# mLSTM phase: the state-update weight moves from the values onto the keys, the GpSimd product goes away, and the Vector engine's per-pair schedule is reordered

A Trainium2 kernel in raw Bass, reviewed for correctness before it was run.

## The reference

~~~python
import jax, jax.numpy as jnp
from jax import lax
import numpy as np
D_MODEL = 1024
BATCH = 1
SEQ = 512
DEPTH = 2
DEC_BATCH = 1
DEC_SEQ = 64
PAST_LEN = 1024
CHUNK = 64
MIX = D_MODEL
A_HEADS = 8
A_KV_HEADS = 2
A_HEAD_DIM = (MIX // 2) // A_HEADS
WINDOW = 128
WINDOW_CHUNKS = WINDOW // CHUNK
ROPE_THETA = 500000.0
ROPE_DIM = A_HEAD_DIM // 4
M_HEADS = 4
M_HEAD_DIM = (MIX // 2) // M_HEADS
D_FF = 4 * D_MODEL
NORM_EPS = 1e-6
NEG = -1e30
A_Q = A_HEADS * A_HEAD_DIM
A_KV = A_KV_HEADS * A_HEAD_DIM
M_W = M_HEADS * M_HEAD_DIM
IN_COLS = A_Q + 2 * A_KV + 4 * M_W + 2 * M_HEADS
kernel_name = 'hymba_mlstm_swa_sink_streaming_step'
def rmsnorm(x, g):
    xf = x.astype(jnp.float32)
    r = lax.rsqrt(jnp.mean(xf * xf, axis=-1, keepdims=True) + NORM_EPS)
    return (xf * r * g.astype(jnp.float32)).astype(x.dtype)
def partial_rotary(x, pos):
    half = ROPE_DIM // 2
    inv = ROPE_THETA ** (-(jnp.arange(half, dtype=jnp.float32) * 2.0 / ROPE_DIM))
    ang = pos[:, None] * inv[None, :]
    cos = jnp.cos(ang)[None, :, None, :]
    sin = jnp.sin(ang)[None, :, None, :]
    xf = x.astype(jnp.float32)
    x1 = xf[..., :half]
    x2 = xf[..., half:ROPE_DIM]
    out = jnp.concatenate([x1 * cos - x2 * sin, x2 * cos + x1 * sin, xf[..., ROPE_DIM:]], axis=-1)
    return out.astype(x.dtype)
def sink_attention(q, k, v, valid, sink):
    B, N, Lq, H, d = q.shape
    G = k.shape[3]
    R = H // G
    qf = q.astype(jnp.float32).reshape(B, N, Lq, G, R, d)
    s = jnp.einsum('bnqgrd,bnkgd->bngrqk', qf, k.astype(jnp.float32)) * (d ** -0.5)
    s = jnp.where(valid[None, :, None, None, None, :], s, NEG)
    sk = sink.astype(jnp.float32).reshape(1, 1, G, R, 1, 1)
    mx = jnp.maximum(jnp.max(s, axis=-1, keepdims=True), sk)
    p = jnp.exp(s - mx)
    p = p / (jnp.sum(p, axis=-1, keepdims=True) + jnp.exp(sk - mx))
    o = jnp.einsum('bngrqk,bnkgd->bnqgrd', p, v.astype(jnp.float32))
    return o.reshape(B, N, Lq, H * d)
def banded_prompt_attention(q, k, v, sink):
    B, T, H, d = q.shape
    NC = T // CHUNK
    P = WINDOW_CHUNKS * CHUNK
    pad = ((0, 0), (P, 0), (0, 0), (0, 0))
    kc = jnp.pad(k, pad).reshape(B, NC + WINDOW_CHUNKS, CHUNK, A_KV_HEADS, d)
    vc = jnp.pad(v, pad).reshape(B, NC + WINDOW_CHUNKS, CHUNK, A_KV_HEADS, d)
    kb = jnp.concatenate([kc[:, j:j + NC] for j in range(WINDOW_CHUNKS + 1)], axis=2)
    vb = jnp.concatenate([vc[:, j:j + NC] for j in range(WINDOW_CHUNKS + 1)], axis=2)
    key_pos = (jnp.arange(NC)[:, None] - WINDOW_CHUNKS) * CHUNK + jnp.arange((WINDOW_CHUNKS + 1) * CHUNK)[None, :]
    valid = key_pos >= 0
    o = sink_attention(q.reshape(B, NC, CHUNK, H, d), kb, vb, valid, sink)
    return o.reshape(B, T, H * d)
def sample_attention(q, k_new, v_new, k_cache, v_cache, sink):
    B, S, H, d = q.shape
    kk = jnp.concatenate([k_cache.astype(k_new.dtype), k_new], axis=1)[:, None]
    vv = jnp.concatenate([v_cache.astype(v_new.dtype), v_new], axis=1)[:, None]
    valid = jnp.ones((1, kk.shape[2]), dtype=bool)
    o = sink_attention(q[:, None], kk, vv, valid, sink)
    return o.reshape(B, S, H * d)
def mlstm_chunkwise(q, k, v, ig, lf, C0, n0, m0, L):
    B, T, H, d = q.shape
    NC = T // L
    def blk(a):
        return a.astype(jnp.float32).reshape(B, NC, L, H, d).transpose(1, 0, 3, 2, 4)
    def gblk(a):
        return a.astype(jnp.float32).reshape(B, NC, L, H).transpose(1, 0, 3, 2)
    causal = jnp.tril(jnp.ones((L, L), dtype=bool))
    def step(carry, xs):
        C, n, m = carry
        qc, kc, vc, ic, fc = xs
        b = jnp.cumsum(fc, axis=-1)
        D = b[..., :, None] - b[..., None, :] + ic[..., None, :]
        D = jnp.where(causal, D, NEG)
        inter = b + m[..., None]
        mt = jnp.maximum(inter, jnp.max(D, axis=-1))
        S = jnp.einsum('bhtd,bhsd->bhts', qc, kc) * jnp.exp(D - mt[..., None])
        w_inter = jnp.exp(inter - mt)
        num = jnp.einsum('bhts,bhsd->bhtd', S, vc) + w_inter[..., None] * jnp.einsum('bhvk,bhtk->bhtv', C, qc)
        den = jnp.sum(S, axis=-1) + w_inter * jnp.einsum('bhk,bhtk->bht', n, qc)
        h = num / jnp.maximum(jnp.abs(den), jnp.exp(-mt))[..., None]
        mL = mt[..., -1]
        ws = jnp.exp(b[..., -1:] - b + ic - mL[..., None])
        decay = jnp.exp(b[..., -1] + m - mL)
        C_new = decay[..., None, None] * C + jnp.einsum('bhs,bhsv,bhsk->bhvk', ws, vc, kc)
        n_new = decay[..., None] * n + jnp.einsum('bhs,bhsk->bhk', ws, kc)
        return (C_new, n_new, mL), h
    carry0 = (C0.astype(jnp.float32), n0.astype(jnp.float32), m0.astype(jnp.float32))
    (C, n, m), hs = lax.scan(step, carry0, (blk(q), blk(k), blk(v), gblk(ig), gblk(lf)))
    h = hs.transpose(1, 0, 3, 2, 4).reshape(B, T, H, d)
    return h, C, n, m
def layer(x, pos, C0, n0, m0, k_cache, v_cache, chunk_len,
          g1, w_in, gate_b, sink, mnorm_g, w_out, g2, w_up, w_down):
    B, T, _ = x.shape
    h = rmsnorm(x, g1)
    z = h @ w_in
    sizes = [A_Q, A_KV, A_KV, M_W, M_W, M_W, M_W, M_HEADS]
    idx = [int(s) for s in np.cumsum(sizes)]
    aq, ak, av, mq, mk, mv, mo, mi, mf = jnp.split(z, idx, axis=-1)
    aq = partial_rotary(aq.reshape(B, T, A_HEADS, A_HEAD_DIM), pos)
    ak = partial_rotary(ak.reshape(B, T, A_KV_HEADS, A_HEAD_DIM), pos)
    av = av.reshape(B, T, A_KV_HEADS, A_HEAD_DIM)
    if k_cache is None:
        attn = banded_prompt_attention(aq, ak, av, sink)
        k_rows = ak[:, -WINDOW:]
        v_rows = av[:, -WINDOW:]
    else:
        attn = sample_attention(aq, ak, av, k_cache, v_cache, sink)
        k_rows = ak
        v_rows = av
    gb = gate_b.astype(jnp.float32)
    ig = mi.astype(jnp.float32) + gb[:M_HEADS]
    lf = jax.nn.log_sigmoid(mf.astype(jnp.float32) + gb[M_HEADS:])
    hm, C, n, m = mlstm_chunkwise(
        mq.reshape(B, T, M_HEADS, M_HEAD_DIM),
        mk.reshape(B, T, M_HEADS, M_HEAD_DIM) * (M_HEAD_DIM ** -0.5),
        mv.reshape(B, T, M_HEADS, M_HEAD_DIM),
        ig, lf, C0, n0, m0, chunk_len)
    hm = rmsnorm(hm, mnorm_g.reshape(M_HEADS, M_HEAD_DIM)).reshape(B, T, M_W)
    hm = hm * jax.nn.sigmoid(mo.astype(jnp.float32))
    mix = jnp.concatenate([attn.astype(x.dtype), hm.astype(x.dtype)], axis=-1)
    x = x + mix @ w_out
    u = rmsnorm(x, g2) @ w_up
    x = x + jnp.square(jax.nn.relu(u)) @ w_down
    return x, k_rows, v_rows, C, n, m
def setup_inputs(seed: int = 0) -> dict:
    key = jax.random.key(seed)
    ks = jax.random.split(key, 20)
    f32 = jnp.float32
    nrm = lambda k, s: jax.random.normal(k, s, dtype=f32)
    gate_b = jnp.concatenate([
        0.1 * nrm(ks[9], (DEPTH, M_HEADS)),
        jnp.linspace(3.0, 6.0, M_HEADS, dtype=f32)[None, :] + 0.1 * nrm(ks[10], (DEPTH, M_HEADS))], axis=-1)
    return {
        'x_prompt': nrm(ks[0], (BATCH, SEQ, D_MODEL)),
        'x_sample': nrm(ks[1], (DEC_BATCH, DEC_SEQ, D_MODEL)),
        'cache_k': nrm(ks[2], (DEPTH, DEC_BATCH, WINDOW, A_KV_HEADS, A_HEAD_DIM)),
        'cache_v': nrm(ks[3], (DEPTH, DEC_BATCH, WINDOW, A_KV_HEADS, A_HEAD_DIM)),
        'state_C': 0.1 * nrm(ks[4], (DEPTH, DEC_BATCH, M_HEADS, M_HEAD_DIM, M_HEAD_DIM)),
        'state_n': 0.1 * nrm(ks[5], (DEPTH, DEC_BATCH, M_HEADS, M_HEAD_DIM)),
        'state_m': 0.5 * nrm(ks[6], (DEPTH, DEC_BATCH, M_HEADS)),
        'norm1_g': 1.0 + 0.02 * nrm(ks[7], (DEPTH, D_MODEL)),
        'w_in': nrm(ks[8], (DEPTH, D_MODEL, IN_COLS)) * D_MODEL ** -0.5,
        'gate_b': gate_b,
        'attn_sink': 0.5 * nrm(ks[11], (DEPTH, A_HEADS)),
        'mnorm_g': 1.0 + 0.02 * nrm(ks[12], (DEPTH, M_W)),
        'w_out': nrm(ks[13], (DEPTH, MIX, D_MODEL)) * MIX ** -0.5,
        'norm2_g': 1.0 + 0.02 * nrm(ks[14], (DEPTH, D_MODEL)),
        'w_up': nrm(ks[15], (DEPTH, D_MODEL, D_FF)) * D_MODEL ** -0.5,
        'w_down': nrm(ks[16], (DEPTH, D_FF, D_MODEL)) * D_FF ** -0.5,
        'final_g': 1.0 + 0.02 * nrm(ks[17], (D_MODEL,)),
    }
def reference(x_prompt, x_sample, cache_k, cache_v, state_C, state_n, state_m,
              norm1_g, w_in, gate_b, attn_sink, mnorm_g, w_out, norm2_g, w_up, w_down, final_g):
    Bp, T, _ = x_prompt.shape
    Bs, S, _ = x_sample.shape
    pos_p = jnp.arange(T, dtype=jnp.float32)
    pos_s = jnp.arange(S, dtype=jnp.float32) + float(PAST_LEN)
    zC = jnp.zeros((Bp, M_HEADS, M_HEAD_DIM, M_HEAD_DIM), jnp.float32)
    zn = jnp.zeros((Bp, M_HEADS, M_HEAD_DIM), jnp.float32)
    zm = jnp.zeros((Bp, M_HEADS), jnp.float32)
    yp, ys = x_prompt, x_sample
    pk, pv, pC, pn, pm = [], [], [], [], []
    sk, sv, sC, sn, sm = [], [], [], [], []
    for l in range(DEPTH):
        w = (norm1_g[l], w_in[l], gate_b[l], attn_sink[l], mnorm_g[l], w_out[l], norm2_g[l], w_up[l], w_down[l])
        yp, k_r, v_r, C, n, m = layer(yp, pos_p, zC, zn, zm, None, None, CHUNK, *w)
        pk.append(k_r); pv.append(v_r); pC.append(C); pn.append(n); pm.append(m)
        ys, k_r, v_r, C, n, m = layer(ys, pos_s, state_C[l], state_n[l], state_m[l], cache_k[l], cache_v[l], S, *w)
        sk.append(k_r); sv.append(v_r); sC.append(C); sn.append(n); sm.append(m)
    y_prompt = rmsnorm(yp, final_g)
    y_sample = rmsnorm(ys, final_g)
    return (y_prompt, y_sample,
            jnp.stack(pk), jnp.stack(pv), jnp.stack(pC), jnp.stack(pn), jnp.stack(pm),
            jnp.stack(sk), jnp.stack(sv), jnp.stack(sC), jnp.stack(sn), jnp.stack(sm))
_drawn_inputs = setup_inputs
def setup_inputs(seed=0):
    import zlib
    import numpy as np
    out = dict(_drawn_inputs(seed))
    spreads = {}
    factors = {'attn_sink': 8.0, 'mnorm_g': 5.29, 'final_g': 8.245, 'norm2_g': 2.972}
    for name, (base, spread) in spreads.items():
        noise = np.random.default_rng([zlib.crc32(name.encode()), seed]).standard_normal(out[name].shape)
        drawn = base * np.exp(spread * noise) if base else spread * noise
        out[name] = __import__('jax').numpy.asarray(drawn.astype(out[name].dtype))
    for name, factor in factors.items():
        out[name] = (out[name] * factor).astype(out[name].dtype)
    return out
~~~

## The kernel before

This version passed the check below.

Parts that the change does not touch are left out, as marked.

~~~python
from contextlib import ExitStack
import concourse.bass as bass
from concourse import mybir
F32 = mybir.dt.float32
F32R = mybir.dt.float32r
ALU = mybir.AluOpType
ACT = mybir.ActivationFunctionType
AX = mybir.AxisListType
P = 128
DM = 1024
KT = DM // P
SEQ, DEC = 512, 64
T = SEQ + DEC
HALF = T // 2
DEPTH = 2
L = 64
NC = T // L
SAMPLE = NC - 1
NP = (NC + 1) // 2
WIN = 128
AH, AG, AD = 8, 2, 64
AJ = AH // AG
MH, MD = 4, 128
AQ, AKV, MW = AH * AD, AG * AD, MH * MD
COL_K, COL_V = AQ, AQ + AKV
COL_MQ = AQ + 2 * AKV
COL_MK, COL_MV, COL_MO = COL_MQ + MW, COL_MQ + 2 * MW, COL_MQ + 3 * MW
COL_GATE = COL_MQ + 4 * MW
GATE_AT = P - 2 * MH
FF = 4 * DM
GROUPS = FF // DM
EPS = 1e-6
A_SCALE = float(AD) ** -0.5
K_SCALE = float(MD) ** -0.5
ROPE_DIM = AD // 4
E_TOP, E_LOW = 1e30, 1e-36
PAST = 1024
S_GATE = 0
S_AK, S_AV = 1, 2
S_AQ = 3
S_MK, S_MQ, S_MO, S_MV = 7, 11, 15, 19
S_WOA, S_WOM = 23, 27
S_MLP = 31
SLOTS = S_MLP + GROUPS * KT
TILES = SLOTS + 8
PAIRS = (S_MLP + 1) // 2 + GROUPS * KT
UP = GROUPS * KT // 2
C_ID, C_ONE, C_COS, C_SIN = 0, 128, 256, 832
C_R = 1408
R_SEL, R_ROW, R_NEG, R_ID = 0, 1024, 1536, 2048
R_COLS = 2176
R_BLOCK = 64 + 4
# ... lines 53 to 78 left out
S_FILL = 6
A_FILL = (9, 3, 1)
P_FILL = (2, 2)
M_FILL = ((2, 1, 2), (2, 2, 2), (2, 2, 2), (2, 2, 2), (2, 1, 0))
def hymba_step(nc, inputs, outs):
# ... lines 84 to 86 left out
    with ExitStack() as ctx:
        def sem(name):
            return ctx.enter_context(nc.semaphore(name))
# ... lines 90 to 141 left out
        g9 = place("g9", [P, 6 * 16])
        gT = place("gT", [P, NP, 3, MH])
        gD = place("gD", [P, NP * MH])
        small = place("small", [P, 64])
        kout = place("kout", [P, 2, P])
        arena = top[0]
        vwin = place("vwin", [P, NC, P])
        kcT = place("kcT", [P, WIN])
        kraw = place("kraw", [P, WIN])
        vcache = place("vcache", [P, WIN])
        pT1 = place("pT1", [P, AJ * P])
        prob = place("prob", [P, AJ, 2 * P], where=tmp_off)
        pT2 = place("pT2", [P, AJ * P], where=tmp_off + AJ * 2 * P * 4)
        end = top[0]
        top[0] = arena
        ktok = place("ktok", [P, MH, MD])
        vtok = place("vtok", [P, MH, MD + 1])
        wsv = place("wsv", [P, MH, MD + 1])
        eexp = place("eexp", [P, MH, P])
        sw = place("sw", [P, MH, P], where=kT_off)
        hx = place("hx", [P, MH, MD + 1], where=xl_off)
        hs = place("hs", [P, MH, MD], where=xl_off + T * 4)
        top[0] = max(top[0], end)
        cout = place("cout", [P, 2, MH * MD], where=arena)
        s21 = place("s21", [P, 2, 4, P], where=arena)
        s34 = place("s34", [P, 4, 2 * P], where=arena + 2 * 4 * P * 4)
        xn = [place("xn_a", [P, 4, T], where=hh_off), place("xn_b", [P, 4, T], where=hl_off)]
        def row(i, q=0):
            return z[32 * q:32 * q + MH, 8 + i, :]
        eps_col = small[:, 0:1]
        sink_c = [small[:, 8 + AJ * l:8 + AJ * (l + 1)] for l in range(DEPTH)]
        nsink_c = [small[:, 16 + AJ * l:16 + AJ * (l + 1)] for l in range(DEPTH)]
        bi_c = [small[0:MH, 24 + l:25 + l] for l in range(DEPTH)]
# ... lines 175 to 182 left out
        psum = ctx.enter_context(nc.psum_tensor("psum", [P, 8, 512], F32))
# ... lines 184 to 206 left out
        s_pr, s_snap = sem("s_pr"), sem("s_snap")
        s_fa, s_fc, s_fd, s_c22 = sem("s_fa"), sem("s_fc"), sem("s_fd"), sem("s_c22")
        s_ev, s_od, s_dm = sem("s_ev"), sem("s_od"), sem("s_dm")
        s_sq, s_sa = sem("s_sq"), sem("s_sa")
        s_dve, s_act, s_pool = sem("s_dve"), sem("s_act"), sem("s_pool")
        s_rot = sem("s_rot")
        s_tab = sem("s_tab")
        s_gf, s_g1, s_g2, s_g3, s_g4 = sem("s_gf"), sem("s_g1"), sem("s_g2"), sem("s_g3"), sem("s_g4")
        s_moz, s_moe = sem("s_moz"), sem("s_moe")
        s_cl = sem("s_cl")
        s_set, s_seta, s_setd = sem("s_set"), sem("s_seta"), sem("s_setd")
        s_gt, s_gtd = sem("s_gt"), sem("s_gtd")
        s_sc, s_neg, s_sn, s_p, s_pn = sem("s_sc"), sem("s_neg"), sem("s_sn"), sem("s_p"), sem("s_pn")
        s_T, s_pt1, s_pt2, s_pv = sem("s_T"), sem("s_pt1"), sem("s_pt2"), sem("s_pv")
        s_aoh, s_ao = sem("s_aoh"), sem("s_ao")
        s_tv, s_vev, s_tk, s_kev, s_wv = sem("s_tv"), sem("s_vev"), sem("s_tk"), sem("s_kev"), sem("s_wv")
        s_e, s_ex, s_swp, s_sw = sem("s_e"), sem("s_ex"), sem("s_swp"), sem("s_sw")
        s_ownc = sem("s_ownc")
        s_own, s_old, s_hx, s_sqh = sem("s_own"), sem("s_old"), sem("s_hx"), sem("s_sqh")
        s_hs, s_back = sem("s_hs"), sem("s_back")
        s_u, s_st = sem("s_u"), sem("s_st")
        s_s2, s_rs, s_hm, s_hmh, s_hmd = sem("s_s2"), sem("s_rs"), sem("s_hm"), sem("s_hmh"), sem("s_hmd")
        s_zclear = sem("s_zclear")
        s_ct, s_co = sem("s_ct"), sem("s_co")
        s_lsq = sem("s_lsq")
        s_lhalf, s_lx, s_xgh = sem("s_lhalf"), sem("s_lx"), sem("s_xgh")
        s_xg, s_yt, s_yed, s_yea = sem("s_xg"), sem("s_yt"), sem("s_yed"), sem("s_yea")
        s_kvo, s_mo, s_cno, s_yo = sem("s_kvo"), sem("s_mo"), sem("s_cno"), sem("s_yo")
        def tile_of(s):
            return s if s < S_WOA else (S_WOA + 2 * (s - S_WOA) if s < S_MLP else s + 8)
        def end_tile(g):
# ... lines 238 to 258 left out
        def tiles_done(kind, c, i):
            return [(u // 8, u % 8 // 4, u % 8 == 7) for u in range(*fills[kind, c, i])
                    if u % 8 == 7 or (u >= 8 * S_WOA and u % 8 == 3)]
        def gate_pieces(c, i):
            done = []
            for cc in range(NC):
                for ii in range(3):
# ... lines 266 to 281 left out
        def n_pt2(l, c):
            return (NC - 1) * l + (c if c < 2 else c - 1)
        def rows(p):
            return L if p == NP - 1 else P
        def pair_cols(p):
# ... lines 287 to 302 left out
        def _(sp):
# ... lines 304 to 373 left out
            sp.wait_ge(s_yo, 5 * 16)
        @block.gpsimd
        def _(pool):
            chain = [0]
            def link(ins):
                chain[0] += 1
                ins.then_inc(s_pool, 1)
                pool.wait_ge(s_pool, chain[0])
            def squares(n):
                if n:
                    pool.wait_ge(s_ss, n)
                tiles = KT if n < 2 * DEPTH else KT - 1
                for k in range(tiles):
                    pool.wait_ge(*x_ready(n, k))
                    if k == 0:
                        link(nc.gpsimd.tensor_tensor(ssum[:], x[:, k, :], x[:, k, :], ALU.mult))
                    else:
                        link(nc.gpsimd.tensor_tensor(sqr[:], x[:, k, :], x[:, k, :], ALU.mult))
                        last = nc.gpsimd.tensor_tensor(ssum[:], ssum[:], sqr[:], ALU.add)
                        if k < tiles - 1:
                            link(last)
                last.then_inc(s_sum, 1)
            nc.gpsimd.memset(z[:, 13, :], 0.0).then_inc(s_zclear, 1)
            for l in range(DEPTH):
                for p in range(NP):
                    pool.wait_ge(s_vev, NP * l + p + 1)
                    if p:
                        pool.wait_ge(s_u, NP * l + p)
                    r = rows(p)
                    w = gT[0:r, p, 0, :].rearrange("p (h o) -> p h o", o=1)
                    nc.gpsimd.tensor_tensor(wsv[0:r], vtok[0:r], w.to_broadcast([r, MH, MD + 1]), ALU.mult).then_inc(s_wv, 1)
                squares(2 * l + 2)
        @block.scalar
        def _(act):
            chain = [0]
            def link(ins):
                chain[0] += 1
                ins.then_inc(s_act, 1)
                act.wait_ge(s_act, chain[0])
            A = nc.scalar.activation
            zf = z[:, :, :].rearrange("p a t -> p (a t)")
            def split(g):
                if g >= SLOTS * DEPTH:
                    return
                l, s = g // SLOTS, g % SLOTS
                n = PAIRS * l + (s + 1) // 2
# ... lines 420 to 422 left out
                if s == 0:
# ... lines 424 to 426 left out
                    return
                k = KT if s < S_WOA or s >= S_MLP else 4
                A(w_hi[:, g % 2, :].rearrange("p (k c) -> p k c", k=k),
                  stage[:, n % 2, :].rearrange("p (k q c) -> p k q c", k=k, q=2)[:, :, (s + 1) % 2, :],
                  ACT.Copy).then_inc(s_hi, 1)
            def norm_tile(n, k):
                act.wait_ge(*x_ready(n, k))
                A(xh[:, k, :], x[:, k, :], ACT.Copy, scale=gain(n, k)).then_inc(s_xh, 1)
            def whole_tile(n, k):
                A(xn[k // 4][:, k % 4, :], x[:, k, :], ACT.Copy, scale=gain(n, k)).then_inc(s_xn, 1)
            def round_sums(l, n, b, lo=0, hi=4):
                act.wait_ge(s_tf, 7 * l + n)
                if b == 1:
                    A(th[:, b, lo:hi, :], t2f[:, lo:hi, :], ACT.Copy, scale=-1.0).then_inc(s_th, 1)
                else:
                    A(th[:, b, lo:hi, :], tf[:, b, lo:hi, :], ACT.Copy).then_inc(s_th, 1)
            def rms_of(n):
                act.wait_ge(s_ss, n + 1)
                link(A(two(rms[:]), psum[:, 4:6, 0:HALF], ACT.Ln, bias=eps_col, scale=1.0 / DM))
                link(A(rms[:], rms[:], ACT.Exp, scale=-0.5))
                A(tmp[1][:], rms[:], ACT.Square, scale=0.5 ** 0.5)
                A(two(tmp[0][:]), psum[:, 4:6, 0:HALF], ACT.Identity, bias=eps_col, scale=1.0 / DM).then_inc(s_r0, 1)
            nc.scalar.preload_act_table_set("natural_log_exp_and_others")
            graw = zf[0:56, 5 * DM:5 * DM + P]
# ... lines 451 to 483 left out
            for l in range(DEPTH):
# ... lines 485 to 519 left out
                def fill(kind, c, i):
                    for s in slots_done(kind, c, i):
                        split(g0 + s + 2)
                        if S_MO <= s < S_MV:
                            act.wait_ge(s_evac, TILES * l + s + 1)
                            A(z[:, 12 + s - S_MO, :], z[:, 12 + s - S_MO, :], ACT.Exp, scale=-1.0).then_inc(s_moe, 1)
                fill("s", 0, 0)
                for c in range(NC):
                    a, nk = NC * l + c, keys(c)
                    act.wait_ge(s_neg, a + 1)
                    if c or l:
                        act.wait_ge(s_T, a)
                    for j in range(AJ):
                        A(prob[:, j, 0:nk], psum[:, 4 + j // 2, (j % 2) * (WIN + L):(j % 2) * (WIN + L) + nk], ACT.Exp,
                          bias=att_s[:, 4 + j:5 + j], scale=A_SCALE, accum_out=att_s[:, 8 + j:9 + j])
                    act.wait_ge(s_sn, a + 1)
                    A(att_s[:, 16:16 + AJ], att_s[:, 12:12 + AJ], ACT.Exp).then_inc(s_p, 1)
                    if c == 3:
                        act.wait_ge(s_g2, l + 1)
                        A(row(5, 1), row(5, 1), ACT.Exp)
                        A(row(5, 2), row(5, 2), ACT.Exp, scale=-2.0)
                        A(row(5), row(5), ACT.Exp)
                        A(g9[0:MH, 32:32 + NP], g9[0:MH, 32:32 + NP], ACT.Exp).then_inc(s_g3, 1)
# ... lines 543 to 547 left out
                    fill("a", c, 0)
                    act.wait_ge(s_T, a + 1)
                    if nk > L:
                        A(pT1[:], psum[:, 6, :], ACT.Copy).then_inc(s_pt1, 1)
                    fill("a", c, 1)
                    act.wait_ge(s_pv, a + 1)
                    A(hid_h[:, 0:AJ, c * L:(c + 1) * L], psum[:, 6, 0:AJ * L].rearrange("p (j q) -> p j q", j=AJ),
                      ACT.Copy).then_inc(s_aoh, 1)
                    fill("a", c, 2)
                ch = lambda b, p: psum[:, b, 0:MH * rows(p)].rearrange("p (h t) -> p h t", h=MH)
                tt = lambda buf, p: buf[:, 0:MH * rows(p)].rearrange("p (h t) -> p h t", h=MH)
                def scores_exp(p):
                    r = rows(p)
                    act.wait_ge(s_e, NP * l + p + 1)
                    A(eexp[0:r, :, 0:r], ch(5, p)[0:r], ACT.Exp).then_inc(s_ex, 1)
                def token_major(p, dst, arrived, done):
                    r = rows(p)
                    act.wait_ge(arrived, NP * l + p + 1)
                    A(dst[0:r, :, 0:MD], psum[0:r, 7, :].rearrange("p (h d) -> p h d", h=MH), ACT.Copy).then_inc(done, 1)
                def own_part(p):
                    r = rows(p)
                    act.wait_ge(s_own, NP * l + p + 1)
                    act.wait_ge(s_hs, NP * l + p)
                    A(hx[0:r, 0:3], three(6, r), ACT.Copy).then_inc(s_ownc, 1)
                def head_squares(p):
                    r = rows(p)
                    for h in range(MH):
                        act.wait_ge(s_hx, MH * (NP * l + p) + h + 1)
                        ins = A(hs[0:r, h, :], hx[0:r, h, 0:MD], ACT.Square, accum_out=h_sum[0:r, h:h + 1])
                    ins.then_inc(s_sqh, 1)
                def head_factor(p):
                    r = rows(p)
                    act.wait_ge(s_s2, NP * l + p + 1)
                    link(A(h_rs[0:r], h_m2[0:r], ACT.Ln))
                    link(A(h_rs[0:r], h_rs[0:r], ACT.Exp, scale=-0.5))
                    A(h_sq[0:r], h_rs[0:r], ACT.Square, scale=0.5 ** 0.5).then_inc(s_rs, 1)
                def finish(p):
                    act.wait_ge(s_hm, NP * l + p + 1)
                    A(hid_h[:, MH:2 * MH, pair_cols(p)], tt(tmp[2], p), ACT.Copy).then_inc(s_hmh, 1)
                act.wait_ge(s_kvo, 16 * 6 * (l + 1))
                scores_exp(0)
                token_major(0, ktok, s_tk, s_kev)
                fill("a", NC, 0)
                fill("p", 0, 0)
                token_major(0, vtok, s_tv, s_vev)
                fill("p", 0, 1)
                for p in range(NP):
                    if p:
                        own_part(p)
                        finish(p - 1)
                    fill("m", p, 0)
                    head_squares(p)
                    if p < NP - 1:
                        token_major(p + 1, vtok, s_tv, s_vev)
                    fill("m", p, 1)
                    if p < NP - 1:
                        scores_exp(p + 1)
                    head_factor(p)
                    if p < NP - 1:
                        token_major(p + 1, ktok, s_tk, s_kev)
                    fill("m", p, 2)
                fill("m", NP, 0)
                finish(NP - 1)
                act.wait_ge(s_co, 2 * (l + 1))
                for w, (co, no) in enumerate(((p_C, p_n), (s_C, s_n))):
                    act.dma_start(co[l, 0].rearrange("h v k -> v h k"),
                                  cout[:, w, :].rearrange("p (h k) -> p h k", h=MH)).then_inc(s_cno, 16)
                    act.dma_start(no[l, 0], kout[0:MH, w, :]).then_inc(s_cno, 16)
                slot_m, tile_m = g0 + S_MLP, TILES * l + S_MLP + 8
                bank_c = 2 * ((tile_m + 1) % 2)
                def up_hi_raw(g, pi):
                    act.wait_ge(*up_loaded(l, g, pi))
                    A(w_tile(w_hi, slot_m), raw_of(pi)[:, :, 0:P], ACT.Copy).then_inc(s_uh, 1)
                def up_hi_s21(u, n=3):
                    act.wait_ge(s_su, 4 * u + n)
# ... lines 623 to 638 left out
                def odd_tile(u, pi):
                    act.wait_ge(s_c22, u + 2)
                    act.wait_ge(s_pr, 7 * u + 7)
                    A(mix[:, 1, 0:HALF], psum[:, 6 + pi % 2, 0:HALF], ACT.Relu, scale=-1.0).then_inc(s_fa, 1)
                    A(mix[:, 1, HALF:T], mix[:, 1, HALF:T], ACT.Relu, scale=-1.0).then_inc(s_od, 1)
                    act.wait_ge(s_fa, u + 3)
                    act.wait_ge(s_od, 2 * u + 1)
# ... lines 646 to 676 left out
                def squares(k):
                    if k >= 3:
                        act.wait_ge(s_sa, 6 * l + k - 2)
                    A((ssum, rms, sqr)[0 if k == 0 else 1 + k % 2][:], x[:, k, :], ACT.Square).then_inc(s_sq, 1)
                def group(g, first=False, last=False):
                    if first:
                        first_pair()
# ... lines 684 to 730 left out
                    for i in range(KT - 1 if last and l == DEPTH - 1 else KT):
# ... lines 732 to 743 left out
                        elif last:
                            act.wait_ge(*x_ready(2 * DEPTH, i))
                            A(xg[:, i, :], x[:, i, :], ACT.Copy, scale=gain(2 * DEPTH, i)).then_inc(s_xg, 1)
                n = 2 * l + 1
                split(g0 + S_WOM + 2)
# ... lines 749 to 773 left out
            def last_gained(half):
                cols = slice(half * HALF, (half + 1) * HALF)
                A(xg[:, KT - 1, cols], x[:, KT - 1, cols], ACT.Copy, scale=gain(2 * DEPTH, KT - 1)).then_inc(s_xgh, 1)
            def last_factor(half):
                lo, hi = ((0, 2), (2, 5))[half]
# ... lines 779 to 783 left out
                A(part(5), part(0), ACT.Square, scale=0.5 ** 0.5)
                A(part(10), sums, ACT.Identity, bias=eps_col, scale=1.0 / DM).then_inc(s_r0, 1)
            def last_columns(t, n, bank):
                m = P if t < 4 else DEC
                act.wait_ge(s_yt, n)
                A(zf[0:m, t * DM + 512:(t + 1) * DM], psum[0:m, bank, :], ACT.Copy,
                  scale=att_s[0:m, t:t + 1]).then_inc(s_yea, 1)
            act.wait_ge(s_lx, 1)
            last_gained(0)
# ... lines 793 to 809 left out
        def _(dve):
# ... lines 811 to 815 left out
            V = nc.vector
# ... lines 817 to 903 left out
            for l in range(DEPTH):
                g0, t0 = SLOTS * l, TILES * l
                def plain(s, out, scale=None):
                    t = t0 + tile_of(s)
                    dve.wait_ge(s_tile, t + 1)
                    if scale is None:
                        return V.tensor_tensor(two(out), acc[t % 2], two(rms[:]), ALU.mult).then_inc(s_evac, 1)
                    return V.scalar_tensor_tensor(two(out), acc[t % 2], scale, two(rms[:]), ALU.mult, ALU.mult).then_inc(s_evac, 1)
                def add_x(t, m):
                    dve.wait_ge(s_tile, t + 1)
# ... lines 914 to 1010 left out
                def gate_of(c, i):
                    for h, n in gate_pieces(c, i):
# ... lines 1013 to 1016 left out
                        V.tensor_scalar(zz, zz, gains[:, 40 + MH * l + h:41 + MH * l + h], None, ALU.mult).then_inc(s_moz, 1)
                def fill(kind, c, i, early=True, late=True):
                    for s, m, whole in tiles_done(kind, c, i):
                        if not early:
# ... lines 1021 to 1029 left out
                for c in range(NC):
# ... lines 1031 to 1059 left out
                    if c == 4:
                        dve.wait_ge(s_gt, l + 1)
                        for q in range(3):
                            V.tensor_copy(gT[:, 0:NP - 1, q, :], psum[:, 7, 0:(NP - 1) * R_BLOCK].rearrange(
                                "p (n c) -> p n c", n=NP - 1)[:, :, 32 * q:32 * q + MH])
                            V.tensor_copy(gT[0:L, NP - 1, q, :],
                                          psum[0:L, 7, (NP - 1) * R_BLOCK + 32 * q:(NP - 1) * R_BLOCK + 32 * q + MH])
                        V.tensor_copy(gD[:], psum[:, 7, 384:384 + NP * MH]).then_inc(s_gtd, 1)
                    fill("a", c, 2)
                    gate_of(c, 2)
                ch = lambda b, p: psum[:, b, 0:MH * rows(p)].rearrange("p (h t) -> p h t", h=MH)
                tt = lambda buf, p: buf[:, 0:MH * rows(p)].rearrange("p (h t) -> p h t", h=MH)
                def weighted(p):
                    r = rows(p)
                    dve.wait_ge(s_swp, NP * l + p + 1)
                    dve.wait_ge(s_ex, NP * l + p + 1)
                    if p == 0:
                        V.memset(vtok[:, :, MD:MD + 1], 1.0)
                    V.tensor_tensor(sw[0:r, :, 0:r], ch(4, p)[0:r], eexp[0:r, :, 0:r], ALU.mult).then_inc(s_sw, 1)
                def new_state(p):
                    r = rows(p)
                    dve.wait_ge(s_own, NP * l + p + 1)
                    dve.wait_ge(s_u, NP * l + p + 1)
                    if p:
                        dve.wait_ge(s_st, NP * l + p)
                    if l or p:
                        dve.wait_ge(s_hs, NP * l + p)
                    V.tensor_copy(hx[0:r, 3], psum[0:r, 5, 0:MD + 1])
                    for h in range(MH):
                        new = psum[:, 4, h * (MD + 1):(h + 1) * (MD + 1)] if h < 3 else psum[:, 5, 2 * (MD + 1):3 * (MD + 1)]
                        if p == 0:
                            ins = V.tensor_copy(cst[:, 0, h], new)
                        else:
                            ins = V.scalar_tensor_tensor(cst[:, p % 2, h], cst[:, old_state(p), h],
                                                         gD[:, p * MH + h:p * MH + h + 1], new, ALU.mult, ALU.add)
                    ins.then_inc(s_st, 1)
                def heads(p):
                    r = rows(p)
                    if p == 0:
                        dve.wait_ge(s_own, NP * l + 1)
                        V.tensor_copy(hx[0:r, 0:3], three(6, r)).then_inc(s_hx, MH)
                    else:
                        dve.wait_ge(s_ownc, (NP - 1) * l + p)
                        dve.wait_ge(s_old, (NP - 1) * l + p)
                        for h in range(MH):
                            old = (psum[0:r, 7, h * (MD + 1):(h + 1) * (MD + 1)] if h < 3
                                   else psum[0:r, 5, MD + 1:2 * (MD + 1)])
                            V.scalar_tensor_tensor(hx[0:r, h], old, gT[0:r, p, 1, h:h + 1], hx[0:r, h], ALU.mult,
                                                   ALU.add).then_inc(s_hx, 1)
                def head_sums(p):
                    r = rows(p)
                    dve.wait_ge(s_hx, MH * (NP * l + p + 1))
                    den = hx[0:r, :, MD]
                    link(V.scalar_tensor_tensor(h_den[0:r], den, EPS, den, ALU.mult, ALU.mult))
                    link(V.tensor_tensor(h_den[0:r], h_den[0:r], gT[0:r, p, 2, :], ALU.max))
                    dve.wait_ge(s_sqh, NP * l + p + 1)
                    V.scalar_tensor_tensor(h_m2[0:r], h_sum[0:r], 1.0 / MD, h_den[0:r], ALU.mult, ALU.add).then_inc(s_s2, 1)
                def scaled(p):
                    r = rows(p)
                    dve.wait_ge(s_rs, NP * l + p + 1)
                    dve.wait_ge(s_s2, NP * l + p + 1)
                    link(V.scalar_tensor_tensor(h_sq[0:r], h_sq[0:r], -1.0, h_m2[0:r], ALU.mult, ALU.mult))
                    link(V.scalar_tensor_tensor(h_rs[0:r], h_sq[0:r], 1.5, h_rs[0:r], ALU.add, ALU.mult))
                    V.tensor_tensor(hs[0:r], hx[0:r, :, 0:MD],
                                    h_rs[0:r].rearrange("p (h o) -> p h o", o=1).to_broadcast([r, MH, MD]),
                                    ALU.mult).then_inc(s_hs, 1)
                def gated(p):
                    dve.wait_ge(s_back, NP * l + p + 1)
                    V.tensor_tensor(tt(tmp[2], p), ch(7, p), z[:, 12:16, pair_cols(p)], ALU.mult).then_inc(s_hm, 1)
                def low_part(p):
                    dve.wait_ge(s_hmh, NP * l + p + 1)
                    V.tensor_tensor(hid_l[:, MH:2 * MH, pair_cols(p)], tt(tmp[2], p), f(hid_h[:, MH:2 * MH, pair_cols(p)]),
                                    ALU.subtract).then_inc(s_hmd, 1)
                weighted(0)
                gate_of(NC, 0)
                fill("a", NC, 0)
                fill("p", 0, 0)
                fill("p", 0, 1)
                for p in range(NP):
                    new_state(p)
                    if p:
                        gated(p - 1)
                    heads(p)
                    if p:
                        low_part(p - 1)
                    else:
                        gate_of(NC, 1)
                    fill("m", p, 0)
                    head_sums(p)
                    fill("m", p, 1)
                    if p < NP - 1:
                        weighted(p + 1)
                    scaled(p)
                    if p < NP - 1:
                        fill("m", p, 2)
                fill("m", NP - 1, 2)
                fill("m", NP, 0, late=False)
                gated(NP - 1)
                for w in range(2):
                    dve.wait_ge(s_ct, 2 * (l + 1))
                    V.tensor_copy(cout[:, w, :], psum[:, 6 - w, :])
                    V.tensor_copy(kout[0:MH, w, :], psum[0:MH, 4, w * P:(w + 1) * P]).then_inc(s_co, 1)
                    if w == 0:
                        low_part(NP - 1)
                fill("m", NP, 0, early=False)
                tile_m, slot_m = t0 + S_MLP + 8, g0 + S_MLP
                hid0 = 8 * GROUPS * l
                bank_d, bank_c = 2 * (tile_m % 2), 2 * ((tile_m + 1) % 2)
                def up_lo_raw(u, pi, n=1):
                    dve.wait_ge(s_uh, 4 * u + n)
                    V.tensor_tensor(w_tile(w_lo, slot_m), raw_of(pi)[:, :, 0:P], f(w_tile(w_hi, slot_m)),
# ... lines 1171 to 1179 left out
                def up_lo_a22(u, pi):
                    dve.wait_ge(s_uh, 4 * u + 4)
                    V.tensor_tensor(w6_l[:], raw_of(pi)[:, 4:8, P:2 * P], f(w6_h[:]), ALU.subtract).then_inc(s_uw, 1)
                def up_sums(g, pi, v, swapped=False):
                    u, raw = UP * l + 4 * g + pi, raw_of(pi)
                    a11, a12, a21, a22 = (raw[:, 4 * j:4 * j + 4, i * P:(i + 1) * P] for i in range(2) for j in range(2))
# ... lines 1186 to 1220 left out
                def first_pair():
# ... lines 1222 to 1237 left out
                    sum_rounded(3, 5)
                def group(g, first=False, last=False):
                    if first:
                        first_pair()
# ... lines 1242 to 1365 left out
            def last_factor(half):
# ... lines 1367 to 1369 left out
                link(V.scalar_tensor_tensor(part(5), part(5), -1.0, part(10), ALU.mult, ALU.mult))
                V.scalar_tensor_tensor(part(0), part(5), 1.5, part(0), ALU.add, ALU.mult).then_inc(s_rms, 1)
                dve.wait_ge(s_rms, 2 * DEPTH + 1 + half)
            zf = z[:, :, :].rearrange("p a t -> p (a t)")
# ... lines 1374 to 1388 left out
        def _(pe):
            M = nc.tensor.matmul
            TR = nc.tensor.transpose
# ... lines 1392 to 1477 left out
            for l in range(DEPTH):
# ... lines 1479 to 1507 left out
                for c in range(NC):
# ... lines 1509 to 1522 left out
                    if c == 5:
                        pe.wait_ge(s_gtd, l + 1)
                    if a:
                        pe.wait_ge(s_ao, a)
# ... lines 1527 to 1550 left out
                    if c == 4:
                        pe.wait_ge(s_g4, l + 1)
                        pe.wait_ge(s_zclear, 1)
                        for p in range(NP):
                            r = L if p == NP - 1 else P
                            TR(psum[0:r, 7, p * R_BLOCK:(p + 1) * R_BLOCK], z[0:R_BLOCK, 13, p * P:p * P + r],
                               ident[0:R_BLOCK, 0:R_BLOCK])
                        M(psum[:, 7, 384:384 + NP * MH], ones[0:MH, :], g9[0:MH, 48:48 + NP * MH], start=True, stop=True).then_inc(s_gt, 1)
                    fill(l, "a", c, 2)
                sel = lambda i: rconst[:, R_SEL + i * P:R_SEL + (i + 1) * P]
                head = lambda p, h: slice(h * rows(p), (h + 1) * rows(p))
                wide = lambda at, p: rconst[:, at:at + MH * P].rearrange("p (h t) -> p h t", h=MH)[:, :, 0:rows(p)]
                def scores(p):
                    r, cs = rows(p), pair_cols(p)
                    if p:
                        pe.wait_ge(s_st, NP * l + p)
                    for h in range(MH):
                        ins = M(psum[0:r, 4, head(p, h)], z[:, h, cs], z[:, 4 + h, cs], start=True, stop=True)
                    ins.then_inc(s_swp, 1)
                def exponents(p):
                    a, r = NP * l + p, rows(p)
                    e5 = psum[:, 5, 0:MH * r].rearrange("p (h t) -> p h t", h=MH)
                    if p:
                        pe.wait_ge(s_hx, MH * a)
                    M(e5, rconst[:, R_ID:R_ID + P], wide(R_NEG, p), start=True, stop=False)
                    M(e5, acl[:, p * P:(p + 1) * P], wide(R_ROW, p), start=False, stop=False)
                    for h in range(MH):
                        ins = M(psum[:, 5, head(p, h)], sel(h), ncr[:, pair_cols(p)], start=False, stop=h == MH - 1)
                    ins.then_inc(s_e, 1)
                def token_major(p, tile, signal):
                    r = rows(p)
                    for h in range(MH):
                        ins = TR(psum[0:r, 7, h * MD:(h + 1) * MD], z[:, tile + h, pair_cols(p)], ident)
                    ins.then_inc(signal, 1)
                part = lambda r, bank, n: psum[0:r, bank, n * (MD + 1):(n + 1) * (MD + 1)]
                def own_keys(p):
                    a, r = NP * l + p, rows(p)
                    pe.wait_ge(s_sw, a + 1)
                    pe.wait_ge(s_vev, a + 1)
                    for h in range(MH):
                        ins = M(part(r, 6, h) if h < 3 else part(r, 5, 0), sw[0:r, h, 0:r], vtok[0:r, h], start=True, stop=True)
                    ins.then_inc(s_own, 1)
                def state_parts(p):
                    a, r = NP * l + p, rows(p)
                    pe.wait_ge(s_kev, a + 1)
                    pe.wait_ge(s_wv, a + 1)
                    for h in range(MH):
                        ins = M(part(P, 4, h) if h < 3 else part(P, 5, 2), ktok[0:r, h], wsv[0:r, h], start=True, stop=True)
                    ins.then_inc(s_u, 1)
                def from_state(p):
                    a, r = NP * l + p, rows(p)
                    pe.wait_ge(s_hm, a)
                    pe.wait_ge(s_st, a)
                    for h in range(MH):
                        ins = M(part(r, 7, h) if h < 3 else part(r, 5, 1), z[:, 4 + h, pair_cols(p)], cst[:, old_state(p), h],
                                start=True, stop=True)
                    ins.then_inc(s_old, 1)
                def back(p):
                    r = rows(p)
                    pe.wait_ge(s_hs, NP * l + p + 1)
                    for h in range(MH):
                        ins = TR(psum[:, 7, head(p, h)], hs[0:r, h], ident[0:r, 0:r])
                    ins.then_inc(s_back, 1)
# ... lines 1614 to 1616 left out
                exponents(0)
                token_major(0, 0, s_tk)
                fill(l, "a", NC, 0)
                fill(l, "p", 0, 0)
                pe.wait_ge(s_kev, NP * l + 1)
                pe.wait_ge(s_evac, TILES * l + S_WOA)
                token_major(0, 8, s_tv)
                fill(l, "p", 0, 1)
                pe.wait_ge(s_ao, NC * (l + 1))
                for p in range(NP):
# ... lines 1627 to 1635 left out
                    if p < NP - 1:
                        scores(p + 1)
                        pe.wait_ge(s_hx, MH * (a + 1))
                        token_major(p + 1, 8, s_tv)
                        exponents(p + 1)
                    fill(l, "m", p, 2)
                    if p < NP - 1:
                        pe.wait_ge(s_vev, a + 2)
                        token_major(p + 1, 0, s_tk)
                fill(l, "m", NP, 0)
# ... lines 1646 to 1656 left out
                bank_d, bank_c = 2 * (tile_m % 2), 2 * ((tile_m + 1) % 2)
                def up_pair(g, pi, first=False, swapped=False):
                    u = UP * l + 4 * g + pi
                    wa, wb = slot_m % 2, (slot_m + 1) % 2
# ... lines 1661 to 1807 left out
_INS = ["x_prompt", "x_sample", "cache_k", "cache_v", "state_C", "state_n", "state_m", "norm1_g", "w_in", "gate_b",
        "attn_sink", "mnorm_g", "w_out", "norm2_g", "w_up", "w_down", "final_g"]
_OUTS = [(1, SEQ, DM), (1, DEC, DM)] + [(DEPTH, 1, WIN, AG, AD)] * 2 + [
    (DEPTH, 1, MH, MD, MD), (DEPTH, 1, MH, MD), (DEPTH, 1, MH)] + [(DEPTH, 1, DEC, AG, AD)] * 2 + [
    (DEPTH, 1, MH, MD, MD), (DEPTH, 1, MH, MD), (DEPTH, 1, MH)]
def kernel(**inputs):
# ... lines 1814 to 1819 left out
    ins = [nc.dram_tensor(name, a.shape, F32, kind="ExternalInput").ap() for name, a in arrays.items()]
    outs = [nc.dram_tensor(f"out_{i}", shape, F32, kind="ExternalOutput").ap() for i, shape in enumerate(_OUTS)]
# ... lines 1822 to 1825 left out
~~~

## The change

The decay weight of the state update is applied to the token-major keys while ScalarE copies them out of PSUM, so `state_parts` multiplies weighted keys by plain `vtok`. This removes `wsv`, `s_wv` and a GpSimd pass from the critical chain. On VectorE, `new_state` is split so that `gated(p - 1)` runs before the four state updates and TensorE can start `from_state(p)` sooner. Head sums and the next pair's weighting also move ahead of the weight-splitting half of the fills.

~~~diff
--- before.py
+++ after.py
@@ -155,9 +155,8 @@
         end = top[0]
         top[0] = arena
         ktok = place("ktok", [P, MH, MD])
         vtok = place("vtok", [P, MH, MD + 1])
-        wsv = place("wsv", [P, MH, MD + 1])
         eexp = place("eexp", [P, MH, P])
         sw = place("sw", [P, MH, P], where=kT_off)
         hx = place("hx", [P, MH, MD + 1], where=xl_off)
         hs = place("hs", [P, MH, MD], where=xl_off + T * 4)
@@ -218,9 +217,9 @@
         s_gt, s_gtd = sem("s_gt"), sem("s_gtd")
         s_sc, s_neg, s_sn, s_p, s_pn = sem("s_sc"), sem("s_neg"), sem("s_sn"), sem("s_p"), sem("s_pn")
         s_T, s_pt1, s_pt2, s_pv = sem("s_T"), sem("s_pt1"), sem("s_pt2"), sem("s_pv")
         s_aoh, s_ao = sem("s_aoh"), sem("s_ao")
-        s_tv, s_vev, s_tk, s_kev, s_wv = sem("s_tv"), sem("s_vev"), sem("s_tk"), sem("s_kev"), sem("s_wv")
+        s_tv, s_vev, s_tk, s_kev = sem("s_tv"), sem("s_vev"), sem("s_tk"), sem("s_kev")
         s_e, s_ex, s_swp, s_sw = sem("s_e"), sem("s_ex"), sem("s_swp"), sem("s_sw")
         s_ownc = sem("s_ownc")
         s_own, s_old, s_hx, s_sqh = sem("s_own"), sem("s_old"), sem("s_hx"), sem("s_sqh")
         s_hs, s_back = sem("s_hs"), sem("s_back")
@@ -394,15 +393,8 @@
                             link(last)
                 last.then_inc(s_sum, 1)
             nc.gpsimd.memset(z[:, 13, :], 0.0).then_inc(s_zclear, 1)
             for l in range(DEPTH):
-                for p in range(NP):
-                    pool.wait_ge(s_vev, NP * l + p + 1)
-                    if p:
-                        pool.wait_ge(s_u, NP * l + p)
-                    r = rows(p)
-                    w = gT[0:r, p, 0, :].rearrange("p (h o) -> p h o", o=1)
-                    nc.gpsimd.tensor_tensor(wsv[0:r], vtok[0:r], w.to_broadcast([r, MH, MD + 1]), ALU.mult).then_inc(s_wv, 1)
                 squares(2 * l + 2)
         @block.scalar
         def _(act):
             chain = [0]
@@ -559,12 +551,19 @@
                 def scores_exp(p):
                     r = rows(p)
                     act.wait_ge(s_e, NP * l + p + 1)
                     A(eexp[0:r, :, 0:r], ch(5, p)[0:r], ACT.Exp).then_inc(s_ex, 1)
-                def token_major(p, dst, arrived, done):
+                def values(p):
                     r = rows(p)
-                    act.wait_ge(arrived, NP * l + p + 1)
-                    A(dst[0:r, :, 0:MD], psum[0:r, 7, :].rearrange("p (h d) -> p h d", h=MH), ACT.Copy).then_inc(done, 1)
+                    act.wait_ge(s_tv, NP * l + p + 1)
+                    A(vtok[0:r, :, 0:MD], psum[0:r, 7, :].rearrange("p (h d) -> p h d", h=MH), ACT.Copy).then_inc(s_vev, 1)
+                def weighted_keys(p):
+                    r = rows(p)
+                    act.wait_ge(s_tk, NP * l + p + 1)
+                    act.wait_ge(s_gtd, l + 1)
+                    for h in range(MH):
+                        ins = A(ktok[0:r, h], psum[0:r, 7, h * MD:(h + 1) * MD], ACT.Copy, scale=gT[0:r, p, 0, h:h + 1])
+                    ins.then_inc(s_kev, 1)
                 def own_part(p):
                     r = rows(p)
                     act.wait_ge(s_own, NP * l + p + 1)
                     act.wait_ge(s_hs, NP * l + p)
@@ -585,27 +584,27 @@
                     act.wait_ge(s_hm, NP * l + p + 1)
                     A(hid_h[:, MH:2 * MH, pair_cols(p)], tt(tmp[2], p), ACT.Copy).then_inc(s_hmh, 1)
                 act.wait_ge(s_kvo, 16 * 6 * (l + 1))
                 scores_exp(0)
-                token_major(0, ktok, s_tk, s_kev)
+                weighted_keys(0)
                 fill("a", NC, 0)
                 fill("p", 0, 0)
-                token_major(0, vtok, s_tv, s_vev)
+                values(0)
                 fill("p", 0, 1)
                 for p in range(NP):
                     if p:
                         own_part(p)
                         finish(p - 1)
                     fill("m", p, 0)
                     head_squares(p)
                     if p < NP - 1:
-                        token_major(p + 1, vtok, s_tv, s_vev)
+                        values(p + 1)
                     fill("m", p, 1)
                     if p < NP - 1:
                         scores_exp(p + 1)
                     head_factor(p)
                     if p < NP - 1:
-                        token_major(p + 1, ktok, s_tk, s_kev)
+                        weighted_keys(p + 1)
                     fill("m", p, 2)
                 fill("m", NP, 0)
                 finish(NP - 1)
                 act.wait_ge(s_co, 2 * (l + 1))
@@ -1075,17 +1074,19 @@
                     dve.wait_ge(s_ex, NP * l + p + 1)
                     if p == 0:
                         V.memset(vtok[:, :, MD:MD + 1], 1.0)
                     V.tensor_tensor(sw[0:r, :, 0:r], ch(4, p)[0:r], eexp[0:r, :, 0:r], ALU.mult).then_inc(s_sw, 1)
-                def new_state(p):
+                def new_state(p, part):
                     r = rows(p)
-                    dve.wait_ge(s_own, NP * l + p + 1)
-                    dve.wait_ge(s_u, NP * l + p + 1)
+                    if part == 0:
+                        dve.wait_ge(s_own, NP * l + p + 1)
+                        dve.wait_ge(s_u, NP * l + p + 1)
+                        if l or p:
+                            dve.wait_ge(s_hs, NP * l + p)
+                        V.tensor_copy(hx[0:r, 3], psum[0:r, 5, 0:MD + 1])
+                        return
                     if p:
                         dve.wait_ge(s_st, NP * l + p)
-                    if l or p:
-                        dve.wait_ge(s_hs, NP * l + p)
-                    V.tensor_copy(hx[0:r, 3], psum[0:r, 5, 0:MD + 1])
                     for h in range(MH):
                         new = psum[:, 4, h * (MD + 1):(h + 1) * (MD + 1)] if h < 3 else psum[:, 5, 2 * (MD + 1):3 * (MD + 1)]
                         if p == 0:
                             ins = V.tensor_copy(cst[:, 0, h], new)
@@ -1135,24 +1136,29 @@
                 fill("a", NC, 0)
                 fill("p", 0, 0)
                 fill("p", 0, 1)
                 for p in range(NP):
-                    new_state(p)
+                    new_state(p, 0)
                     if p:
                         gated(p - 1)
+                    new_state(p, 1)
                     heads(p)
                     if p:
                         low_part(p - 1)
                     else:
                         gate_of(NC, 1)
-                    fill("m", p, 0)
                     head_sums(p)
-                    fill("m", p, 1)
+                    fill("m", p, 0, late=False)
+                    fill("m", p, 1, late=False)
                     if p < NP - 1:
                         weighted(p + 1)
                     scaled(p)
                     if p < NP - 1:
+                        fill("m", p, 0, early=False)
+                        fill("m", p, 1, early=False)
                         fill("m", p, 2)
+                fill("m", NP - 1, 0, early=False)
+                fill("m", NP - 1, 1, early=False)
                 fill("m", NP - 1, 2)
                 fill("m", NP, 0, late=False)
                 gated(NP - 1)
                 for w in range(2):
@@ -1592,11 +1598,10 @@
                     ins.then_inc(s_own, 1)
                 def state_parts(p):
                     a, r = NP * l + p, rows(p)
                     pe.wait_ge(s_kev, a + 1)
-                    pe.wait_ge(s_wv, a + 1)
                     for h in range(MH):
-                        ins = M(part(P, 4, h) if h < 3 else part(P, 5, 2), ktok[0:r, h], wsv[0:r, h], start=True, stop=True)
+                        ins = M(part(P, 4, h) if h < 3 else part(P, 5, 2), ktok[0:r, h], vtok[0:r, h], start=True, stop=True)
                     ins.then_inc(s_u, 1)
                 def from_state(p):
                     a, r = NP * l + p, rows(p)
                     pe.wait_ge(s_hm, a)
~~~

## The check

The check is the build for the chip, then a run in the instruction-level simulator with its race detector on. The run must end, and the outputs must be finite and agree with the reference within bounds. The ways it can end:

A. it passes
B. a data race: two accesses to the same memory (SBUF, PSUM or DRAM) that nothing orders, a PSUM bank conflict among them
C. a semaphore race: a wait that different increments can meet, or an increment or clear that is not ordered with a wait and can change what the wait sees
D. deadlock or hang: instructions wait on each other for ever, whether the build finds the cycle, the simulator stops, or the run times out
E. NaN or inf turns up in an output or on the way
F. wrong values: finite, but they differ from the reference by more than the check allows
G. a read of memory that was never written or still holds another tile's data, or an access out of bounds
H. the build refuses the kernel: no space, an operand or instruction that the hardware rules do not allow, or a check of the builder such as low-precision accumulation
I. the chip stops the program with an error

## The review, before the run

**Algebra.** The old product was `ktokᵀ @ (w·vtok)` and the new one is `(w·ktok)ᵀ @ vtok`. The ones column still gives the sum of w·k. A per-partition `scale=` with `ACT.Copy` is already used in `norm_tile` and `last_columns`. Safe.

**`gT` on ScalarE.** `weighted_keys` waits `s_gtd, l + 1`, which is raised once per layer after the `gT` copies. Layer 1 rewrites `gT` only after `s_gt`, and by then TensorE has consumed every layer-0 `s_kev`. Safe.

**`vtok` without `s_wv`.** `own_keys(p)` waits `s_sw` and `s_vev`. `state_parts(p)` overwrites bank 4, which `weighted(p)` reads, so it must follow `own_keys` on TensorE. The ones-column memset precedes the `s_sw` increment. `values(p + 1)` waits `s_tv`, which TensorE raises after `state_parts(p)`. Safe.

**`ktok` reuse.** `s_tk` for p+1 is raised after `state_parts(p)` in TensorE order. Safe.

**Arena.** `eexp` moves from floats 1552–2064 to 1032–1544, over the tail of `vwin`, `kcT`, `kraw`, `vcache` and eight floats of `pT1`. ScalarE has passed the last `s_pv`, `s_kvo` and `s_e` before `scores_exp(0)`. `s34` already covers 1024–2048, so the next layer's cache loads must already come after the MLP. `end` is 2048 floats, so nothing overflows. Safe.

**GpSimd.** `squares(2l+2)` keeps its own `s_ss` and `x_ready` waits. Safe.

**Fill order.** A slot is 8 units and a pair's fills are at most 6. If the late half is the low-part weight split for slot s+2, as the ScalarE `fill` suggests, it still runs before that slot is needed. Early halves keep their order. A tile that starts in a fill needs an evacuation at least five units back, which `head_sums` does not block. No cycle found.

**`hx` and `cst`.** The `hx[0:r, 3]` copy precedes `gated`, so `s_hm` → `from_state` → `s_old` still orders it before `heads`. The `s_st` self-wait stays in part 1. Safe.

**PSUM bank 5: least trust.** For p ≥ 1 it holds three regions:
- columns 0–128: own keys of head 3, read by `new_state(p, 0)`;
- columns 129–257: `from_state` head 3, `part(r, 5, 1)`;
- columns 258–386: state part of head 3, `part(P, 5, 2)`, read by the last update in `new_state(p, 1)`.

`from_state(p)` waits `pe.wait_ge(s_hm, a)` and `pe.wait_ge(s_st, a)` with a = NP·l + p. The `s_st` value a means that `new_state(p - 1)` is done. It says nothing about `new_state(p)`, which raises a+1.

Before the change, `gated(p - 1)` came after the whole of `new_state(p)` on VectorE. Reaching `s_hm` = a therefore also proved that the bank-5 reads of pair p were over.

Now the order is `new_state(p, 0)`, `gated(p - 1)`, `new_state(p, 1)`. At p = 1, l = 0, `gated(0)` raises `s_hm` to 1 while `s_st` is already 1. TensorE may run all four matmuls, the fourth writing bank 5 columns 129–257. VectorE meanwhile runs four updates, the fourth reading bank 5 columns 258–386.

`s_old` is awaited only in `heads(p)`, after that read, and TensorE waits for `s_st` = a+1 only after `from_state(p)`, for instance in `scores(p + 1)`. Neither direction is ordered. The same holds for p = 1..4 in both layers.

The bytes are disjoint, so the values would come out right in a byte-level model. The Trainium skill's page "PSUM — Partial Sum Buffer" says that a TensorE write and a VectorE access to one bank and quadrant collide even at different addresses. The older code respects this: `new_state` also waits `s_u` before reading the own-keys region of bank 5.

The omitted TensorE loop lines could hold an extra `s_st` wait, but the old order gave no reason for one. Bank 4 is safe because `scores(p + 1)` waits `s_st`.

Chances: A 15%, B 73%, C 2%, D 4%, E 1%, F 2%, G 1%, H 1%, I 1%.

Forecast: B.

## The result

The version failed with a data race.

~~~text
PsumBankConflict: PSUM bank conflict (core 0): PE WRITE(psum) and the earlier DVE READ(psum) both use PSUM bank 5, partitions 0-31, and nothing orders them: the earlier instruction is DVE instruction #327 and engine PE is only synchronized with DVE instructions through #323. Two engines may not access one 2048-byte PSUM bank within the same 32-partition quadrant at the same time, reads included and whether or not their bytes overlap (here partitions 0-127 on DVE and 0-127 on PE): the bank is one single-ported RAM per partition and the hardware does not arbitrate. On trn2 the NEFF runs to completion and NRT reports TRAINIUM_NC_ERROR_TYPE_PSUM_COLLISION (NRT_EXEC_COMPLETED_WITH_ERR, code 1004), a colliding read can return corrupted data and a colliding Activation or DVE write is mostly dropped; measured for every pairing of a PE write, an Activation read or write and a DVE read or write in one block, clean across quadrants and across banks. Order the two with a semaphore wait, or put them on different banks. (neuron-cc's scheduler fences such pairs, in a pass concourse does not run; Tile serializes the accesses to each PSUM bank.)
Prior Instruction I-3389 : DVE TensorScalarPtr out=[dt.float32@cst_81_set+903:[[1548, 128], [1, 129]]] in=[dt.float32@cst_81_set+387:[[1548, 128], [1, 129]], dt.float32@gD_84_set+7:[[20, 128], [1, 1]], dt.float32@psum_set+2818:[[4096, 128], [1, 129]]] op0=AluOpType.mult reverse0=False op1=AluOpType.add reverse1=False apply_transpose=False is_tensor_scalar_addr=False is_scalar_tensor_tensor=True is_tensor_tensor_scan=False negate_second_output=False  update:S[s_st]++1
Current Instruction I-7413 :  PE Matmult out=[dt.float32@psum_set+2689:[[4096, 128], [1, 129]]] in=[dt.float32@cst_81_set+387:[[1548, 128], [1, 129]], dt.float32@z_57_set+4160:[[9216, 128], [1, 128]]] start_tensor_calc=True stop_tensor_calc=True tile_size=(128, 128) tile_position=(0, 0)  update:S[s_old]++1
~~~

## The repair

A later version passed the same check. Against the failing version:

~~~diff
--- before.py
+++ after.py
@@ -1076,30 +1076,29 @@
                         V.memset(vtok[:, :, MD:MD + 1], 1.0)
                     V.tensor_tensor(sw[0:r, :, 0:r], ch(4, p)[0:r], eexp[0:r, :, 0:r], ALU.mult).then_inc(s_sw, 1)
                 def new_state(p, part):
                     r = rows(p)
                     if part == 0:
                         dve.wait_ge(s_own, NP * l + p + 1)
                         dve.wait_ge(s_u, NP * l + p + 1)
                         if l or p:
                             dve.wait_ge(s_hs, NP * l + p)
+                            dve.wait_ge(s_st, NP * l + p)
                         V.tensor_copy(hx[0:r, 3], psum[0:r, 5, 0:MD + 1])
-                        return
-                    if p:
-                        dve.wait_ge(s_st, NP * l + p)
-                    for h in range(MH):
+                    for h in (3,) if part == 0 else range(3):
                         new = psum[:, 4, h * (MD + 1):(h + 1) * (MD + 1)] if h < 3 else psum[:, 5, 2 * (MD + 1):3 * (MD + 1)]
                         if p == 0:
                             ins = V.tensor_copy(cst[:, 0, h], new)
                         else:
                             ins = V.scalar_tensor_tensor(cst[:, p % 2, h], cst[:, old_state(p), h],
                                                          gD[:, p * MH + h:p * MH + h + 1], new, ALU.mult, ALU.add)
-                    ins.then_inc(s_st, 1)
+                    if part:
+                        ins.then_inc(s_st, 1)
                 def heads(p):
                     r = rows(p)
                     if p == 0:
                         dve.wait_ge(s_own, NP * l + 1)
                         V.tensor_copy(hx[0:r, 0:3], three(6, r)).then_inc(s_hx, MH)
                     else:
                         dve.wait_ge(s_ownc, (NP - 1) * l + p)
                         dve.wait_ge(s_old, (NP - 1) * l + p)
                         for h in range(MH):
~~~

## Which parts matter

Each of these was run through the same check:

- only the part of the repair at lines 1085 to 1089 (from `V.tensor_copy(hx[0:r, 3], psum[0:r, 5, 0:MD + 1])`) of the failing version: failed with a data race, as before
- only the part of the repair at lines 1096 to 1096 (from `ins.then_inc(s_st, 1)`) of the failing version: failed with a data race, as before

## Why

**The fault.** It lies in three pieces of code taken together:
- the new VectorE order `new_state(p, 0)`, `gated(p - 1)`, `new_state(p, 1)`;
- the loop `for h in range(MH)`, left entirely in the second half, whose h = 3 trip reads `psum[:, 5, 2 * (MD + 1):3 * (MD + 1)]`;
- `from_state`, whose only waits are `pe.wait_ge(s_hm, a)` and `pe.wait_ge(s_st, a)`, and whose h = 3 matmul writes `part(r, 5, 1)`.

**Reading the message.** The DVE input `psum_set+2818` is 5·512 + 258, which is bank 5, column 2·129. The scalar `gD_84_set+7` is `p * MH + h` with p = 1, h = 3. So the reader is the last state update of pair 1, and it carries the `s_st` increment.

The PE output `psum_set+2689` is 5·512 + 129. Its stationary operand `z_57_set+4160` is 7·576 + 128, which is tile 4 + 3 at the columns of pair 1. So the writer is the fourth matmul of `from_state(1)`.

**Order of events.** Write a = NP·l + 1. `new_state` for pair 0 has brought `s_st` to a. VectorE copies the own-keys part of bank 5, then `gated(0)` brings `s_hm` to a. Both waits of `from_state(1)` are now met.

Four updates of pair 1 are still to come on VectorE, and the fourth reads bank 5. Being synchronized only through #323, with the reader at #327, fits `gated(0)` at #323 and the updates at #324 to #327.

Nothing orders the pair the other way either, because VectorE waits for `s_old` only in `heads`, after the updates. The columns 129–257 and 258–386 are disjoint, but the rule is per bank and quadrant.

Before the change the whole of `new_state(p)` stood before `gated(p - 1)`. Then `s_hm` = a also vouched for the bank-5 reads. The split dropped that guarantee and left the waits of `from_state` as they were.

**The repair.** `for h in (3,) if part == 0 else range(3):`, with the `return` removed, puts the bank-5 update ahead of `gated(p - 1)`. The `s_hm` wait covers it again. The three updates left in the second half read bank 4, which `from_state` does not write. `scores(p + 1)`, which does write bank 4, waits for `s_st` = NP·l + p + 1.

This is a cure. A semaphore wait that was already there now orders the two accesses.

`if part:` before `ins.then_inc(s_st, 1)` keeps one increment per pair. The `s_st` wait moves into the first half because the h = 3 update there reads state that the previous pair wrote.

**The runs of parts.**
- Lines 1085 to 1089 alone still race. The unguarded increment then fires twice per pair, so every `s_st` threshold is met early. In layer 0, for instance, `scores(1)` waits for 1. The first half of pair 0 already supplies that, before the second half has read bank 4. The message of that run is not printed, so this place is the likely one but not proven.
- Line 1096 alone changes nothing. In the failing version the first half returns before that line. The same program fails in the same way.

Both parts are therefore needed together. The repaired version keeps the weighted keys, the removal of `wsv`, `s_wv` and the GpSimd product, and the reordered fills, so none of these causes the failure.

**Not settled.** The operands do not show which layer conflicted. By the lines printed, pairs 2 to 4 lack the same order, but no run shows it. Whether widening the `s_st` wait from `if p` to `if l or p` is needed is not shown either.

## On a chip

It would do harm on a chip whenever the two accesses overlap in time. The Trainium skill's page "PSUM — Partial Sum Buffer" and the tool message both say that a PE write and a VectorE read of one bank and quadrant are not arbitrated: the run ends with status 1004 and the read can return wrong data, here the new state of head 3. How often the two would overlap is not shown.

## The review in hindsight

The review was right, down to the two instructions. The deciding step was to ask what `s_hm` = a still proved after the reordering: "Reaching `s_hm` = a therefore also proved that the bank-5 reads of pair p were over." Before that it had compared the `s_st` threshold a in `from_state` with the a + 1 that `new_state(p)` raises, and judged by bank instead of by disjoint columns.

It also checked the opposite direction, through `s_old` in `heads`, before calling the pair unordered. It stated openly that the unprinted TensorE lines might hold another wait. It placed the case at l = 0.

## What to carry to other kernels

When an instruction that raises a semaphore is moved ahead of others on its engine, list every wait on that semaphore and what it used to prove about the instructions now behind it. For PSUM, do this per bank and 32-partition quadrant, with reads included, since two engines on disjoint columns of one bank and quadrant still conflict. When one routine is split into two calls, count its increments again: run without the guard on `then_inc`, the repair here still raced.
